# A change to a kernel

A Trainium2 kernel in Tile. Each change is traced through the code before it is run; then its result is given, and at the end why.

## The inputs

From the reference program:

~~~python
D_MODEL = 2048
BATCH = 1
SEQ = 512
DEPTH = 1
H_A = 8
DQK_A = 128
DV_A = 256
D_A = H_A * DV_A
QK_A = H_A * DQK_A
CHUNK = 64
CONV_K = 4
H_B = 16
D_NOPE = 128
D_ROPE = 64
D_HQK = D_NOPE + D_ROPE
D_VB = 128
D_B = H_B * D_VB
Q_LORA = 512
KV_LORA = 512
Q_BLOCK = 128
ROPE_THETA = 10000.0
EPS = 1e-6
NEG_INF = -1e30
SPLIT_SIZES = (QK_A, QK_A, D_A, D_A, H_A, H_A, D_A, Q_LORA, KV_LORA, D_ROPE, D_B, D_MODEL, D_MODEL)
N_IN = sum(SPLIT_SIZES)
kernel_name = "hybrid_mlstm_mla_gated_block"
_drawn_inputs = setup_inputs
def setup_inputs(seed: int = 0) -> dict:
    key = jax.random.key(seed)
    ks = jax.random.split(key, 16)
    f32 = jnp.float32
    def nrm(k, shape, scale):
        return jax.random.normal(k, shape, f32) * scale
    x = nrm(ks[0], (BATCH, SEQ, D_MODEL), 1.0)
    positions = (jax.random.randint(ks[1], (BATCH, 1), 0, 1024, dtype=jnp.int32)
                 + jnp.arange(SEQ, dtype=jnp.int32)[None, :])
    norm_g = 1.0 + nrm(ks[2], (DEPTH, D_MODEL), 0.02)
    w_in = nrm(ks[3], (DEPTH, D_MODEL, N_IN), D_MODEL ** -0.5)
    kb1, kb2 = jax.random.split(ks[4])
    gate_bias = jnp.concatenate([nrm(kb1, (DEPTH, H_A), 0.1),
                                 jnp.linspace(3.0, 6.0, H_A, dtype=f32)[None, :] + nrm(kb2, (DEPTH, H_A), 0.1)], axis=-1)
    conv_w = nrm(ks[5], (DEPTH, CONV_K, 2 * QK_A), CONV_K ** -0.5)
    mlstm_norm_g = 1.0 + nrm(ks[6], (DEPTH, D_A), 0.02)
    w_a = nrm(ks[7], (DEPTH, D_A, D_MODEL), D_A ** -0.5)
    q_lat_g = 1.0 + nrm(ks[8], (DEPTH, Q_LORA), 0.02)
    kv_lat_g = 1.0 + nrm(ks[9], (DEPTH, KV_LORA), 0.02)
    w_uq = nrm(ks[10], (DEPTH, Q_LORA, H_B * D_HQK), Q_LORA ** -0.5)
    w_ukv = nrm(ks[11], (DEPTH, KV_LORA, H_B * (D_NOPE + D_VB)), KV_LORA ** -0.5)
    q_norm_g = 1.0 + nrm(ks[12], (DEPTH, D_HQK), 0.02)
    k_norm_g = 1.0 + nrm(ks[13], (DEPTH, D_HQK), 0.02)
    w_b = nrm(ks[14], (DEPTH, D_B, D_MODEL), D_B ** -0.5)
    w_out = nrm(ks[15], (DEPTH, D_MODEL, D_MODEL), D_MODEL ** -0.5)
    return {"x": x, "positions": positions, "norm_g": norm_g, "w_in": w_in, "gate_bias": gate_bias,
            "conv_w": conv_w, "mlstm_norm_g": mlstm_norm_g, "w_a": w_a, "q_lat_g": q_lat_g,
            "kv_lat_g": kv_lat_g, "w_uq": w_uq, "w_ukv": w_ukv, "q_norm_g": q_norm_g,
            "k_norm_g": k_norm_g, "w_b": w_b, "w_out": w_out}
def setup_inputs(seed=0):
    import zlib
    import numpy as np
    out = dict(_drawn_inputs(seed))
    spreads = {}
    factors = {'norm_g': 7.557,
     'mlstm_norm_g': 8.0,
     'q_lat_g': 8.0,
     'kv_lat_g': 8.0,
     'q_norm_g': 8.0,
     'k_norm_g': 8.0}
    for name, (base, spread) in spreads.items():
        noise = np.random.default_rng([zlib.crc32(name.encode()), seed]).standard_normal(out[name].shape)
        drawn = base * np.exp(spread * noise) if base else spread * noise
        out[name] = __import__('jax').numpy.asarray(drawn.astype(out[name].dtype))
    for name, factor in factors.items():
        out[name] = (out[name] * factor).astype(out[name].dtype)
    return out
~~~

## The kernel

This version passes the check below. Parts that the changes do not touch are left out, as marked.

~~~python
import math
from contextlib import ExitStack
from itertools import chain
import numpy as np
import concourse.bass as bass
import concourse.tile as tile
from concourse import mybir
from concourse._compat import with_exitstack
F32 = mybir.dt.float32
F32R = mybir.dt.float32r
BF16 = mybir.dt.bfloat16
I32 = mybir.dt.int32
AF = mybir.ActivationFunctionType
ALU = mybir.AluOpType
AX = mybir.AxisListType
P = 128
S = 512
T = S // P
D = 2048
KD = D // P
EPS = 1e-6
MASKED = -1e30
H_A, DK_A, DV_A = 8, 128, 256
H_B, DN, DR, DVB = 16, 128, 64, 128
DHQ = DN + DR
LORA = 512
KL = LORA // P
OFF_QA, OFF_KA, OFF_VA, OFF_OA, OFF_IF, OFF_ZA = 0, 1024, 2048, 4096, 6144, 6160
OFF_C, OFF_ZB, OFF_GA, OFF_GB = 8208, 9296, 11344, 13392
NB_RAW, NB_W, NB_L, NB_A, NB_B, NB_HEAD, NB_T, NB_ACC, NB_AUX = 4, 3, 2, 15, 12, 17, 6, 5, 3
NB_X, NB_RING, NB_HI, NB_LO = 5, 8, 3, 2
KEYS_AHEAD, ATTN_STEP, MLSTM_STEP, OUT_AHEAD, RELOAD_STEP = 8000, 7800, 6000, 10000, 4000
EARLY = {"lat", "c", "gz", "vh", "vl", "rope", "rk"}
@with_exitstack
def hybrid_kernel(
    ctx: ExitStack,
    tc: tile.TileContext,
    x, positions, norm_g, w_in, gate_bias, conv_w, mlstm_norm_g, w_a,
    q_lat_g, kv_lat_g, w_uq, w_ukv, q_norm_g, k_norm_g, w_b, w_out,
    ident_c, tri_c, mask_c, freq_c,
    out,
):
    nc = tc.nc
    V, A, G, PE, SP = nc.vector, nc.scalar, nc.gpsimd, nc.tensor, nc.sync
    cst = ctx.enter_context(tc.tile_pool(name="cst", bufs=1))
    sp = ctx.enter_context(tc.tile_pool(name="sp", bufs=4))
    tp = ctx.enter_context(tc.tile_pool(name="tp", bufs=NB_T))
    pa = ctx.enter_context(tc.tile_pool(name="pa", bufs=NB_ACC, space=bass.MemoryType.PSUM))
    pb = ctx.enter_context(tc.tile_pool(name="pb", bufs=NB_AUX, space=bass.MemoryType.PSUM))
    dp = ctx.enter_context(tc.tile_pool(name="dp", bufs=1, space=bass.MemoryType.DRAM))
    cst.tile([P, 168], F32, tag="pad", name="pad")
    pools = {}
    def open_pool(name, side="left"):
        guard = tc.tile_pool(name=name, bufs=1, side=side, reuse_waits="tile")
        pools[name] = (guard, guard.__enter__())
        return pools[name][1]
    def close_pool(name):
        pools.pop(name)[0].__exit__(None, None, None)
    uid = [0]
    def nm(s):
        uid[0] += 1
        return f"{s}_{uid[0]}"
    def const(shape, dt, name):
        return cst.tile(shape, dt, tag=name, name=name)
    big_pool = []
    def big(shape, dt, name):
        p, n = big_pool[name in EARLY and len(big_pool) > 1]
        return p.tile(shape, dt, tag="big", name=nm(name), bufs=n)
    def tmp(n, name, dt=F32):
        return tp.tile([P, 516], dt, tag="tmp", name=nm(name))[:, :n]
    def small(shape, name, bufs=None):
        return sp.tile(shape, F32, tag=name, name=nm(name), bufs=bufs)
    def acc():
        return pa.tile([P, 512], F32, tag="acc", name=nm("acc"))
    def aux():
        return pb.tile([P, 512], F32, tag="aux", name=nm("aux"))
    def f32(ap):
        return ap.bitcast(F32)
    def split(dst_hi, dst_lo, src):
        A.copy(dst_hi, src)
        return V.tensor_tensor(dst_lo, src, f32(dst_hi), ALU.subtract)
    def split_scaled(dst_hi, dst_lo, src, scale):
        A.activation(dst_hi, src, AF.Copy, scale=scale)
        V.scalar_tensor_tensor(dst_lo, src, scale, f32(dst_hi), ALU.mult, ALU.subtract)
    def mm3(ps, lh, ll, rh, rl, start, stop):
        PE.matmul(ps, lh, rh, start=start, stop=False)
        PE.matmul(ps, lh, rl, start=False, stop=False)
        PE.matmul(ps, ll, rh, start=False, stop=stop)
    def rsqrt(dst, a, n):
        y = small([P, n], "rs_y")
        t = small([P, n], "rs_t")
        G.tensor_tensor(y, a, mhalf[:, :n], ALU.pow)
        G.tensor_tensor(t, a, y, ALU.mult)
        G.tensor_tensor(t, t, y, ALU.mult)
        G.tensor_scalar(t, t, -0.5, 1.5, ALU.mult, ALU.add)
        G.tensor_tensor(dst, t, y, ALU.mult)
    loads = [None]
    wpool = [None]
    low = [None]
    def behind_weights():
        return tc.issue_after(low[0].ins)
    def load_w(src, col, width, kn, first=0):
        per = max(1, 512 // width)
        hi = lo = None
        for i in range(kn):
            k = (i + first) % kn
            if k % per == 0:
                wp = wpool[0]
                raw = wp.tile([P, per, width], F32, tag="raw", name=nm("raw"), bufs=NB_RAW)
                loads[0] = SP.dma_start(
                    raw,
                    src[k * P:(k + per) * P, col:col + width].rearrange("(r p) c -> p r c", p=P),
                )
                hi = wp.tile([P, per, width], F32R, tag="whi", name=nm("whi"), bufs=NB_W)
                lo = wp.tile([P, per, width], F32R, tag="wlo", name=nm("wlo"), bufs=NB_L)
                low[0] = split(hi, lo, raw)
            yield hi[:, k % per, :], lo[:, k % per, :]
    later = []
    def run_later():
        if later:
            later.pop(0)()
    def proj_tok(weights, width, lhs, kn, evac):
        ps = [acc() for _ in range(T)]
        for k, (wh, wl) in enumerate(weights):
            lh, ll = lhs(k)
            for t in range(T):
                mm3(ps[t][:, :width], lh[:, t * P:(t + 1) * P], ll[:, t * P:(t + 1) * P], wh, wl,
                    k == 0, k == kn - 1)
            run_later()
            if k < kn - 1:
                yield T * 3 * width
# ... lines 132 to 134 left out
    def proj_ch(weights, nsub, rhs, kn, evac):
        ps = [acc() for _ in range(nsub)]
        for k, (wh, wl) in enumerate(weights):
            rh, rl = rhs(k)
            for s in range(nsub):
                mm3(ps[s], wh[:, s * P:(s + 1) * P], wl[:, s * P:(s + 1) * P], rh, rl,
                    k == 0, k == kn - 1)
            run_later()
            if k < kn - 1:
                yield nsub * 3 * S
        for s in range(nsub):
            evac(s, ps[s])
        yield nsub * 3 * S
    def drain(gen):
        for _ in gen:
            pass
    def weave(main, filler):
        for want in main:
            while want > 0:
                got = next(filler, None)
                if got is None:
                    break
                want -= got
    sap = open_pool("sap")
    h8p = open_pool("h8p", "right")
    hp = open_pool("hp", "right")
    wpool[0] = open_pool("wpc")
    x_in = {}
    def load_x(k):
        x_in[k] = tmp(512, "xr").rearrange("p (t c) -> p t c", t=T)
        SP.dma_start(x_in[k], x[0, :, k * P:(k + 1) * P].rearrange("(t p) c -> p t c", p=P))
    load_x(0)
    ident = const([P, P], F32, "ident")
    SP.dma_start(ident, ident_c)
    ng = const([P, KD], F32, "ng")
    SP.dma_start(ng, norm_g.rearrange("o (k p) -> p (o k)", p=P))
    hT = {}
    ssx = const([P, KD, T], F32, "ssx")
    junk = const([P, 512], BF16, "junk")
    H8 = KD // 2
    hN, a11, sh, sl, whole = {}, [], [], [], {}
    def make_h(k):
# ... lines 177 to 180 left out
        hi = hp.tile([P, S], F32R, tag=f"hh{k}", name=nm("hh"))
        lo = hp.tile([P, S], F32R, tag=f"hl{k}", name=nm("hl"))
# ... lines 183 to 185 left out
        if half == 0:
            whole[j] = sap.tile([P, 2, S], F32, tag=f"sh{j}", name=nm("hn"))
# ... lines 188 to 190 left out
    def get_h(k):
        if k + 2 < KD and k + 2 not in hT:
            load_x(k + 2)
        if k + 1 < KD and k + 1 not in hT:
            make_h(k + 1)
        return hT[k]
    load_x(1)
    make_h(0)
    wg_raw = const([P, KD, 16], F32, "wg_raw")
    cq_d = [dp.tile([P, 2, 512], F32, tag=f"cq{i}", name=f"cq{i}") for i in range(2)]
    ckv_d = [dp.tile([P, 2, 512], F32, tag=f"ckv{i}", name=f"ckv{i}") for i in range(2)]
    misc = const([P, T, 80], F32, "misc")
    def evac_c(g):
        def evac(t, ps):
            q, kv = cq_d[t // 2][:, t % 2, :], ckv_d[t // 2][:, t % 2, :]
            cc = tmp(368, "cc")
            A.copy(cc, ps)
            if g == 0:
                A.dma_start(q[:, 0:368], cc)
            elif g == 1:
                A.dma_start(q[:, 368:512], cc[:, 0:144])
                A.dma_start(kv[:, 0:224], cc[:, 144:368])
            else:
                A.dma_start(kv[:, 224:512], cc[:, 0:288])
                V.tensor_copy(misc[:, t, :], ps[:, 288:368])
        return evac
    def load_c(col, gates):
        wp, n = wpool[0], 352 if gates else 368
        for k in range(KD):
            raw = wp.tile([P, 384], F32, tag="raw", name=nm("raw"), bufs=NB_RAW - 1)
            loads[0] = SP.dma_start(raw[:, :n], w_in[k * P:(k + 1) * P, col:col + n])
            hi = wp.tile([P, 384], F32R, tag="whi", name=nm("whi"), bufs=NB_W)
            lo = wp.tile([P, 384], F32R, tag="wlo", name=nm("wlo"), bufs=NB_L)
            split(hi[:, :n], lo[:, :n], raw[:, :n])
            if gates:
                split(hi[:, 352:368], lo[:, 352:368], wg_raw[:, k, :])
            yield hi[:, :368], lo[:, :368]
    drain(proj_tok(load_c(OFF_C, False), 368, get_h, KD, evac_c(0)))
    mhalf = const([P, 32], F32, "mhalf")
    G.memset(mhalf, -0.5)
# ... lines 231 to 238 left out
    def spread_r():
        ps = aux()
        for t in range(T):
            dg = tmp(P, "diag")
            V.tensor_scalar(dg, ident, r[:, t:t + 1], None, ALU.mult)
            PE.matmul(ps[:, t * P:(t + 1) * P], ones, dg, start=True, stop=True)
        A.copy(rB, ps)
    htop_d = [dp.tile([P, 2, S], F32, tag=f"ht{k}", name=f"ht{k}") for k in range(H8)]
    def build(j):
        f = whole[j]
        def normal():
            V.tensor_tensor(f, f, rB.unsqueeze(1).broadcast_to([P, 2, S]), ALU.mult)
        def parts():
            a = sap.tile([P, 2, 256], F32R, tag=f"a11_{j}", name=nm("a11"))
            b = tmp(512, "a21", F32R).rearrange("p (a c) -> p a c", a=2)
            for dst, n in ((a, 0), (b, 256)):
                split(dst[:, 0, :], dst[:, 1, :], f[:, 0, n:n + 256])
                SP.dma_start(htop_d[j][:, :, n:n + 256], f32(dst))
            hi = h8p.tile([P, S], F32R, tag=f"h8h{j}", name=nm("h8h"))
            lo = h8p.tile([P, S], F32R, tag=f"h8l{j}", name=nm("h8l"))
            split(hi, lo, f[:, 1, :])
            a11.append(a)
            hN[H8 + j] = (hi, lo)
        sums = []
        def combine():
            a, b = tmp(512, "s12"), tmp(512, "s34")
            s1, s2, s3, s4 = a[:, 0:256], a[:, 256:512], b[:, 0:256], b[:, 256:512]
            V.tensor_tensor(s1, f[:, 0, 256:512], f[:, 1, 256:512], ALU.add)
            V.tensor_tensor(s3, f[:, 0, 0:256], f[:, 0, 256:512], ALU.subtract)
            V.tensor_tensor(s2, s1, f[:, 0, 0:256], ALU.subtract)
            V.tensor_tensor(s4, f[:, 1, 0:256], s2, ALU.subtract)
            sums.extend((a, b))
        def split_sums():
            hi = sap.tile([P, 4, 256], F32R, tag=f"sh{j}", name=nm("sh"))
            lo = sap.tile([P, 4, 256], F32R, tag=f"sl{j}", name=nm("sl"))
            for n, src in enumerate(sums):
                src = src.rearrange("p (a c) -> p a c", a=2)
                split(hi[:, 2 * n:2 * n + 2, :], lo[:, 2 * n:2 * n + 2, :], src)
            sh.append(hi)
            sl.append(lo)
# ... lines 279 to 293 left out
    cw = const([P, KD, 4], F32, "cw")
# ... lines 295 to 310 left out
    for _ in proj_tok(load_c(OFF_C + 368, False), 368, get_h, KD, evac_c(1)):
# ... lines 312 to 345 left out
    v_d = [[dp.tile([P, T, 512], F32, tag=f"v{n}{i}", name=f"v{n}{i}") for n in "hl"] for i in range(4)]
    o_d, z_d, ga_g, gb_g = [
        [dp.tile([P, T, 512], F32, tag=f"{n}{i}", name=f"{n}{i}") for i in range(4)] for n in ("od", "zd", "gga", "ggb")]
    def tanh_out(dst):
        def done(t, src, inner):
            o = src if inner else tmp(512, "ot")
            A.activation(o, src, AF.Tanh, scale=0.5)
            A.dma_start(dst[:, t, :], o)
        return done
    def silu_out(dst):
        def done(t, src, inner):
            o = tmp(512, "ot")
            A.activation(o, src, AF.Tanh, scale=0.5)
            V.scalar_tensor_tensor(o, o, 1.0, src, ALU.add, ALU.mult)
            A.dma_start(dst[:, t, :], o)
        return done
    def split_out(dst):
        def done(t, src, inner):
            hi, lo = tmp(512, "oh", F32R), tmp(512, "ol", F32R)
            split(hi, lo, src)
            A.dma_start(dst[0][:, t, :], f32(hi))
            A.dma_start(dst[1][:, t, :], f32(lo))
        return done
    def strassen(jobs, comb):
        count = [0]
        def load(src, row, col, ring):
            if ring:
                q = count[0] % NB_RING
                count[0] += 1
                raw = st["rra" if q < NB_RING - 1 else "rrb"].tile([P, 2, 512], F32, tag=f"rr{q}", name=nm("rr"))
            else:
                raw = st["rx"].tile([P, 2, 512], F32, tag="rx", name=nm("rx"), bufs=NB_X)
            SP.dma_start(raw, src[row:row + 256, col:col + 512].rearrange("(r p) c -> p r c", p=P))
            return raw
        half = H8 * P
        def prep(c, p, j):
            src, col = c["src"], c["col"]
            x, ring = c["x"], c["ring"]
            row = j * 256
            def minus(dst, a, b):
                V.tensor_tensor(dst, a, b, ALU.subtract)
            if p == 0:
# ... lines 388 to 400 left out
        def part(c, p, j):
            w = c["ring"][1 if p in (3, 4) else 2, j] if p in (3, 4, 5) else c["x"][j]
            hi = st["wh"].tile([P, 2, 512], F32R, tag="sthi", name=nm("wh"), bufs=NB_HI)
            lo = st["wl"].tile([P, 2, 512], F32R, tag="stlo", name=nm("wl"), bufs=NB_LO)
            split(hi, lo, w)
            c["w"] = c.get("w", []) + [(hi, lo)]
# ... lines 407 to 429 left out
        def finish(c, p):
            ps, outs = c["ps"], c["outs"]
            def keep(name, src):
                c[name] = st["s15"].tile([P, 2, 512], F32, tag=name, name=nm(name))
                later.extend(lambda i=i: A.copy(c[name][:, i, :], src[i]) for i in range(2))
            def summed(i, t, n, a, b, op):
                o = tmp(512, "co")
                V.tensor_tensor(o, a, b, op)
                outs[n](t, o, True)
# ... lines 439 to 454 left out
        for src, col, outs in jobs:
# ... lines 456 to 470 left out
    def comb_h(p, k):
        while len(a11 if p == 0 else sh) <= k:
            run_later()
        if p == 0:
            return a11[k][:, 0, :], a11[k][:, 1, :]
        if p in (5, 6):
            n = slice((p - 5) * 256, (p - 4) * 256)
            return tuple(x[:, n] for x in hN[H8 + k])
        n = {1: 0, 2: 1, 3: 3, 4: 2}[p]
        return sh[k][:, n, :], sl[k][:, n, :]
    STP = ("rra", "rx", "wl", "wh", "rrb", "s15")
    st = {n: open_pool(n, "right") for n in STP}
    jobs = []
    for off, dst, kind in ((OFF_OA, o_d, tanh_out), (OFF_ZA, z_d, silu_out), (OFF_GA, ga_g, tanh_out),
                           (OFF_GB, gb_g, tanh_out), (OFF_VA, v_d, split_out)):
# ... lines 486 to 492 left out
    def rope_setup():
# ... lines 494 to 499 left out
        MAGIC = 12582912.0
# ... lines 501 to 503 left out
        rest = math.pi / 2
        parts = []
        for _ in range(4):
# ... lines 507 to 514 left out
        SC = [2.7557319e-06, -1.9841270e-04, 8.3333333e-03, -1.6666667e-01]
        CC = [-2.7557319e-07, 2.4801587e-05, -1.3888889e-03, 4.1666667e-02, -0.5]
# ... lines 517 to 549 left out
        def rope_tables(g, tab):
            ta, tb = tab[:, 0], tab[:, 1]
            g1 = g[:, 0:32].unsqueeze(1).broadcast_to([P, T, 32])
            g2 = g[:, 32:64].unsqueeze(1).broadcast_to([P, T, 32])
            G.tensor_tensor(ta[:, :, 0:32], cos_t, g1, ALU.mult)
            G.tensor_tensor(ta[:, :, 32:64], cos_t, g2, ALU.mult)
            V.scalar_tensor_tensor(tb[:, :, 0:32], sin_t, -1.0, g2, ALU.mult, ALU.mult)
            G.tensor_tensor(tb[:, :, 32:64], sin_t, g1, ALU.mult)
            return ta, tb
# ... lines 559 to 573 left out
    def early():
        for i, (src, gain) in enumerate(((cq_d, qlg), (ckv_d, kvlg))):
            lats.append(latent(i, src, gain))
            next(lats[i])
        yield
        for _ in rope_setup():
            yield
        for lat in lats:
            next(lat)
            yield
    lats, side = [], None
    last = 28 * len(jobs) - 9
    for n, _ in enumerate(strassen(jobs, comb_h)):
# ... lines 587 to 591 left out
        if side is not None:
            for _ in range(2):
                next(side, None)
    while later:
        run_later()
    drain(side)
    for n in reversed(STP):
        close_pool(n)
    big_pool[0] = (open_pool("bpb"), NB_B)
    htp = open_pool("htp", "right")
    for k in range(H8):
        ht = htp.tile([P, 2, S], F32R, tag=f"ht{k}", name=nm("ht"))
        SP.dma_start(f32(ht), htop_d[k])
        hN[k] = (ht[:, 0, :], ht[:, 1, :])
    def load_h(col):
        return load_w(w_in, col, 256, KD, first=H8)
    def get_n(k):
        return hN[(k + H8) % KD]
    gb_d = [dp.tile([P, 2, S], F32, tag=f"gb{p}", name=f"gb{p}") for p in range(8)]
    ga_d = [dp.tile([P, 2, S], F32, tag=f"ga{p}", name=f"ga{p}") for p in range(8)]
    def pair_proj(p, c):
        qn = big([P, T, 2, DN], F32, "qn")
        qr = tmp(512, "qr").rearrange("p (t u f) -> p t u f", t=T, u=2)
        ss = small([P, 2, T, 2], "ss")
        def evac_q(t, ps):
            pv = ps.rearrange("p (u f) -> p u f", u=2)
            A.copy(qn[:, t], pv[:, :, 0:DN])
            V.tensor_copy(qr[:, t], pv[:, :, DN:DHQ])
            for u in range(2):
                A.activation(junk[:, :DHQ], pv[:, u, :], AF.Square, accum_out=ss[:, 0, t, u:u + 1])
        yield from proj_tok(load_w(w_uq, p * 384, 384, KL), 384, lambda k: latT[0][k], KL, evac_q)
        kn = big([P, T, 2, DN], F32, "kn")
        vh = big([P, T, 2, DVB], F32R, "vh")
        vl = big([P, T, 2, DVB], F32R, "vl")
        def evac_kv(t, ps):
            pv = ps.rearrange("p (u w f) -> p u w f", u=2, w=2)
            V.tensor_copy(kn[:, t], pv[:, :, 0, :])
            split(vh[:, t], vl[:, t], pv[:, :, 1, :])
            for u in range(2):
                A.activation(junk[:, :DN], pv[:, u, 0, :], AF.Square, accum_out=ss[:, 1, t, u:u + 1])
        yield from proj_tok(load_w(w_ukv, p * 512, 512, KL), 512, lambda k: latT[1][k], KL, evac_kv)
        ms = small([P, 2, T, 2], "ms")
        V.tensor_tensor(ss[:, 1], ss[:, 1], ssr.unsqueeze(2).broadcast_to([P, T, 2]), ALU.add)
# ... lines 635 to 638 left out
        G.tensor_scalar(srq, rs[:, 0], DHQ ** -0.5, None, ALU.mult)
        qro = tmp(512, "qro").rearrange("p (t u f) -> p t u f", t=T, u=2)
        qrt = tmp(512, "qrt").rearrange("p (t u f) -> p t u f", t=T, u=2)
        def ub(tab):
            return tab.unsqueeze(2).broadcast_to([P, T, 2, tab.shape[-1]])
# ... lines 644 to 646 left out
        G.tensor_tensor(qro, qro, qrt, ALU.add)
        krs = tmp(512, "krs").rearrange("p (t u f) -> p t u f", t=T, u=2)
        G.tensor_tensor(krs, ub(krope), rs[:, 1].unsqueeze(3).broadcast_to([P, T, 2, DR]), ALU.mult)
        G.tensor_tensor(kn, kn, rs[:, 1].unsqueeze(3).broadcast_to([P, T, 2, DN]), ALU.mult)
        c.update(qn=qn, kn=kn, vh=vh, vl=vl, qro=qro, krs=krs, srq=srq)
    def pair_gate(p, c):
        gz = c["gz"] = big([P, 2, S], F32, "gz")
        def evac(s, ps):
            th = tmp(512, "th")
            A.activation(th, ps, AF.Tanh, scale=0.5)
            V.scalar_tensor_tensor(gz[:, s, :], th, 1.0, ps, ALU.add, ALU.mult)
        yield from proj_ch(load_h(OFF_ZB + p * 256), 2, get_n, KD, evac)
    def halves(u):
        return slice(u * 64, u * 64 + 64), slice(64 - u * 64, 128 - u * 64)
    def rope_operands(c):
# ... lines 662 to 669 left out
        for u in range(2):
            own, other = halves(u)
            G.memset(f32(lo[other, u, :]), 0.0)
            split(q[own, u, :], q[other, u, :], ps["qro"][own])
            split(hi[own, u, :], lo[own, u, :], ps["krs"][own])
            G.tensor_copy(hi[other, u, :], f32(hi[own, u, :]))
    def transposed(src, scale, name):
        ps = aux()
        for t in range(T):
            PE.transpose(ps[:, t * P:(t + 1) * P], src(t), ident)
        o = big([P, 2, S], F32R, name)
        if scale is None:
            split(o[:, 0, :], o[:, 1, :], ps)
        else:
            split_scaled(o[:, 0, :], o[:, 1, :], ps, scale)
        return o
    def scores(c, u, i):
# ... lines 687 to 699 left out
        V.tensor_tensor(nmx, nmx, sc, ALU.mult)
        pr = h[i] = tmp(512, "pr")
        l = small([P, 1], "l")
        A.activation(pr[:, :n], ps[:, :n], AF.Exp, bias=nmx, scale=sc, accum_out=l)
        V.reciprocal(l, l)
        V.tensor_scalar(pr[:, :n], pr[:, :n], l, None, ALU.mult)
    def probs_t(c, u, i):
# ... lines 707 to 718 left out
        na = min(2, i + 1)
        split(pt_a[0][:, 0:na, ib], pt_a[1][:, 0:na, ib], pv[:, 0:na, :])
        if i >= 2:
            nb = i - 1
            ob = slice(i * P - 256, i * P - 256 + P)
            split(pt_b[:, 0, 0:nb, ob], pt_b[:, 1, 0:nb, ob], pv[:, 2:2 + nb, :])
    def values(p, c, u):
        pt_a, pt_b = c[u]["pa"], c[u]["pb"]
        po = aux()
        for j in range(T):
            if j < 2:
                s0 = j * P
                rh, rl = pt_a[0][:, j, s0:], pt_a[1][:, j, s0:]
            else:
                s0 = 256
                rh, rl = pt_b[:, 0, j - 2, :], pt_b[:, 1, j - 2, :]
            mm3(po[:, s0:], c["vh"][:, j, u, :], c["vl"][:, j, u, :], rh, rl, j == 0, j == T - 1)
        go = tmp(512, "go")
        V.tensor_tensor(go, po, c["gz"][:, u, :], ALU.mult)
        SP.dma_start(gb_d[p][:, u, :], go)
    def pair_attn(p, c):
        for u in range(2):
            c[u] = dict(
                qnT=transposed(lambda t: c["qn"][:, t, u, :], gqn[:, 0:1], "qnT"),
                knT=transposed(lambda t: c["kn"][:, t, u, :], gkn[:, 0:1], "knT"),
            )
            if u == 0:
                rope_operands(c)
        yield KEYS_AHEAD
        for step in ("S00 S01", "X00 S02", "X01 S03", "X02 S10", "X03 S11", "O0 X10 S12", "X11 S13", "X12", "X13", "O1"):
            for w in step.split():
                u = int(w[1])
                if w[0] == "S":
                    scores(c, u, int(w[2]))
                elif w[0] == "X":
                    probs_t(c, u, int(w[2]))
                else:
                    drain(gates[p] or ())
                    values(p, c, u)
            yield ATTN_STEP
    nT = const([P, S], F32R, "nT")
    G.memset(f32(nT), 0.0)
# ... lines 761 to 766 left out
    def mlstm_gates():
        gt = small([P, T, 16], "gt", bufs=1)
        for t in range(T):
            V.scalar_tensor_tensor(gt[:, t, :], misc[:, t, 64:80], r[:, t:t + 1], gbias, ALU.mult, ALU.add)
        fp, ip = gt[:, :, 8:16], gt[:, :, 0:8]
        e = small([P, T, 8], "lg_e", bufs=1)
        V.scalar_tensor_tensor(e, fp, -1.0, fp, ALU.mult, ALU.max)
        A.activation(e, e, AF.Exp, scale=-1.0)
        zq = small([P, T, 8], "lg_z", bufs=1)
        V.tensor_scalar(zq, e, 2.0, None, ALU.add)
        V.reciprocal(zq, zq)
        V.tensor_tensor(zq, zq, e, ALU.mult)
        wq = small([P, T, 8], "lg_w", bufs=1)
        V.tensor_tensor(wq, zq, zq, ALU.mult)
        V.tensor_scalar(e, wq, 1.0 / 17.0, None, ALU.mult)
# ... lines 782 to 787 left out
        yield 6000
        lfT = tmp(512, "lfT")[:8, :]
        iT = tmp(512, "iT")[:8, :]
        mT = tmp(512, "mT")[:8, :]
        ps = aux()
        ps2 = aux()
# ... lines 794 to 797 left out
        V.tensor_copy(iT, ps2[:8, :])
        yield 3000
        V.tensor_tensor_scan(mT, lfT, iT, 0.0, ALU.add, ALU.max)
        ps = aux()
        for t in range(T):
            PE.matmul(ps[:8, t * P:(t + 1) * P], lf[:, t, :], tri, start=True, stop=True)
        V.tensor_tensor(iT, mT, ps[:8, :], ALU.subtract)
        split(nT[0:8, :], nT[32:40, :], iT)
        yield 4000
        ps = aux()
        lff = lf.rearrange("p t h -> p (t h)")
        PE.matmul(ps[:, 0:32], tri, lff, start=True, stop=True)
        PE.matmul(ps[:, 32:64], ones, lff, start=True, stop=True)
        for t in range(T):
            PE.transpose(ps[:, 64 + 8 * t:72 + 8 * t], mT[:, t * P:(t + 1) * P], ident[:8, :8])
        gs = const([P, T, 8], F32, "gs")
        V.tensor_copy(gs.rearrange("p t h -> p (t h)"), ps[:, 32:64])
        A.activation(emm.rearrange("p t h -> p (t h)"), ps[:, 64:96], AF.Exp, scale=-1.0)
        for j in range(T):
            V.tensor_tensor(ab[:, j, j, :], ip[:, j, :], ps[:, 8 * j:8 * j + 8], ALU.subtract)
            for i in range(j + 1, T):
                V.tensor_tensor(ab[:, j, i, :], ab[:, j, i - 1, :], gs[:, i - 1, :], ALU.add)
    cs = [dict() for _ in range(8)]
    first = pair_gate(0, cs[0])
    weave(chain(*lats), first)
    drain(first)
    drain(pair_proj(0, cs[0]))
    second = pair_gate(1, cs[1])
    weave(mlstm_gates(), second)
    drain(second)
    gates = [None, None] + [pair_gate(p, cs[p]) for p in range(2, 8)]
    for p in range(8):
        proj = pair_proj(p + 1, cs[p + 1]) if p < 7 else iter(())
        weave(pair_attn(p, cs[p]), chain(gates[p] or (), proj, *gates[max(2, p + 1):p + 3]))
        drain(proj)
        cs[p] = None
    close_pool("bpb")
    close_pool("bpa")
    big_pool[:] = [(open_pool("bph"), NB_HEAD)]
    def conv_qk(p, base, blk, res):
        def evac(s, ps):
            k = blk + 2 * p + s
            xp = tmp(516, "xp")
            G.memset(xp[:, 0:3], 0.0)
            A.copy(xp[:, 3:515], ps)
            o = big([P, 2, S], F32R, "qkT")
            cv = tmp(512, "cv")
            th = tmp(512, "th")
            def taps(j0, j1):
                for j in range(j0, j1):
                    V.scalar_tensor_tensor(cv, xp[:, j:j + S], cw[:, k, j:j + 1], cv, ALU.mult, ALU.add)
            def first():
                V.tensor_scalar(cv, xp[:, 3:515], cw[:, k, 3:4], None, ALU.mult)
                taps(0, 1)
            def second():
                taps(1, 3)
                A.activation(th, cv, AF.Tanh, scale=0.5)
            def third():
                V.scalar_tensor_tensor(cv, th, 1.0, cv, ALU.add, ALU.mult)
                A.copy(o[:, 0, :], cv)
            def fourth():
                V.tensor_tensor(o[:, 1, :], cv, f32(o[:, 0, :]), ALU.subtract)
            later.extend((first, second, third, fourth))
            res.append(o)
        yield from proj_ch(load_h(base + p * 256), 2, get_n, KD, evac)
    def head_load(h, c):
        cols = slice((h % 2) * 256, (h % 2 + 1) * 256)
        vh = c["vh"] = big([P, T, 288], F32R, "vh")
        G.memset(f32(vh[:, :, 256:257]), 1.0)
        G.memset(f32(vh[:, :, 257:258]), 0.0)
        SP.dma_start(f32(vh[:, :, 0:256]), v_d[h // 2][0][:, :, cols])
        yield
        vl = c["vl"] = big([P, T, 288], F32R, "vl")
        G.memset(f32(vl[:, :, 256:258]), 0.0)
        SP.dma_start(f32(vl[:, :, 0:256]), v_d[h // 2][1][:, :, cols])
        yield
        to = big([P, T, 256], F32, "to")
        SP.dma_start(to, o_d[h // 2][:, :, cols])
        yield
        og = c["og"] = big([P, T, 256], F32, "og")
        SP.dma_start(og, z_d[h // 2][:, :, cols])
        yield
        yield
        yield
        with behind_weights():
            V.scalar_tensor_tensor(og, to, 1.0, og, ALU.add, ALU.mult)
    def head_mlstm(h, c):
        qT, kT, vh, vl = (c[n] for n in ("qT", "kT", "vh", "vl"))
        pn = aux()
        PE.matmul(pn, pick[:, h:h + 1].broadcast_to([P, P]), nT, start=True, stop=True)
        wd_a = big([P, 2, S], F32, "wda")
        wd_b = big([P, 2, 256], F32, "wdb")
        pt_a = [big([P, 2, S], F32R, "sta") for _ in range(2)]
        pt_b = big([P, 2, 2, 256], F32R, "stb")
        def dst(j):
            if j < 2:
                return wd_a[:, j, j * P:], pt_a[0][:, j, j * P:], pt_a[1][:, j, j * P:]
            o = (j - 2) * P
            return wd_b[:, j - 2, o:], pt_b[:, 0, j - 2, o:], pt_b[:, 1, j - 2, o:]
        for j in range(T):
            wd, sh, sl = dst(j)
            n = S - j * P
            V.tensor_scalar(wd[:, 0:P], pn[:, j * P:(j + 1) * P], ab[:, j, j, h:h + 1], None, ALU.max)
            for i in range(j, T):
                o = (i - j) * P
                A.activation(wd[:, o:o + P], wd[:, 0:P] if i == j else pn[:, i * P:(i + 1) * P], AF.Exp,
                             bias=ab[:, j, i, h:h + 1], scale=-1.0)
            G.affine_select(wd[:, 0:P], wd[:, 0:P], [[1, P]], ALU.is_ge, 0.0, base=0, channel_multiplier=-1)
            ps = aux()
            jb = slice(j * P, (j + 1) * P)
            i0 = min(j * P, 256)
            mm3(ps[:, i0:], kT[:, 0, jb], kT[:, 1, jb], qT[:, 0, i0:], qT[:, 1, i0:], True, True)
            V.scalar_tensor_tensor(wd, ps[:, j * P:], 0.25 * DK_A ** -0.5, wd, ALU.mult, ALU.mult)
            split(sh, sl, wd)
            yield MLSTM_STEP
        num = big([P, T, 288], F32, "num")
        ss = small([P, T], "ssn")
        for i in range(T):
            ps = aux()
            for j in range(i + 1):
                _, sh, sl = dst(j)
                o = slice((i - j) * P, (i - j + 1) * P)
                mm3(ps[:, :258], sh[:, o], sl[:, o], vh[:, j, 0:258], vl[:, j, 0:258], j == 0, j == i)
            A.copy(num[:, i, 0:258], ps[:, :258])
            A.activation(junk[:, :256], ps[:, :256], AF.Square, accum_out=ss[:, i:i + 1])
            yield MLSTM_STEP
        den = small([P, T], "den")
        V.scalar_tensor_tensor(den, num[:, :, 256], -1.0, num[:, :, 256], ALU.mult, ALU.max)
        V.tensor_tensor(den, den, emm[:, :, h], ALU.max)
        V.reciprocal(den, den)
        ms = small([P, T], "msn")
        V.tensor_tensor(ms, ss, den, ALU.mult)
        V.scalar_tensor_tensor(ms, ms, 1.0 / DV_A, den, ALU.mult, ALU.mult)
        V.tensor_scalar(ms, ms, EPS, None, ALU.add)
        rs = small([P, T], "rsn")
        rsqrt(rs, ms, T)
        G.tensor_tensor(rs, rs, den, ALU.mult)
        c.update(num=num, rs=rs)
    def head_scale(h, c):
        num, rs, og = (c[n] for n in ("num", "rs", "og"))
        with behind_weights():
            for t in range(T):
                V.scalar_tensor_tensor(og[:, t, :], num[:, t, 0:256], rs[:, t:t + 1], og[:, t, :], ALU.mult, ALU.mult)
    def head_out(h, c):
        for s in range(2):
            ps = aux()
            for t in range(T):
                PE.transpose(ps[:, t * P:(t + 1) * P], c["og"][:, t, s * P:(s + 1) * P], ident)
            go = tmp(512, "go")
            A.activation(go, ps, AF.Copy, scale=mgh[:, 2 * h + s:2 * h + s + 1])
            SP.dma_start(ga_d[h][:, s, :], go)
        hs[h] = None
    def pair_qk(p):
        qs, ks = [], []
        yield from conv_qk(p, OFF_QA, 0, qs)
        yield from conv_qk(p, OFF_KA, 8, ks)
        for u in range(2):
            hs[2 * p + u].update(qT=qs[u], kT=ks[u])
    hs = [dict() for _ in range(H_A)]
    drain(pair_qk(0))
    while later:
        run_later()
    drain(head_load(0, hs[0]))
    def reload(src, pool, dst):
        for p in range(8):
            for s in range(2):
                g = pool.tile([P, 2, S], F32R, tag="g", name=nm("g"), bufs=16)
                SP.dma_start(f32(g[:, 1, :]), src[p][:, s, :])
                split(g[:, 0, :], g[:, 1, :], f32(g[:, 1, :]))
                dst.append((g[:, 0, :], g[:, 1, :]))
                yield RELOAD_STEP
    def lazily(g, rest):
        def get(k):
            while k >= len(g):
                next(rest)
            return g[k]
        return get
    u_t = []
    def out_b(d):
        u = up.tile([P, T, 512], F32, tag=f"u{d}", name=f"u{d}")
        SP.dma_start(u, gb_g[d])
        u_t.append(u)
        def evac(t, ps):
            V.scalar_tensor_tensor(u[:, t, :], u[:, t, :], 1.0, ps, ALU.add, ALU.mult)
        yield from proj_tok(load_w(w_b, d * 512, 512, KD), 512, get_gb, KD, evac)
    def heads():
        for h in range(H_A):
            ahead = head_load(h + 1, hs[h + 1]) if h + 1 < H_A else iter(())
            for n, want in enumerate(head_mlstm(h, hs[h])):
                next(ahead, None)
                if h and n == 2:
                    head_scale(h - 1, hs[h - 1])
                if h and n == 4:
                    head_out(h - 1, hs[h - 1])
                yield want
            drain(ahead)
            if h % 2:
                yield None
        yield OUT_AHEAD
        head_scale(H_A - 1, hs[H_A - 1])
        yield OUT_AHEAD
        head_out(H_A - 1, hs[H_A - 1])
    filler = pair_qk(1)
    done = 0
    for want in heads():
        if want is not None:
            weave([want], filler)
            continue
        done += 1
        if done < 4:
            drain(filler)
            while later:
                run_later()
            if done < 3:
                filler = pair_qk(done + 1)
            else:
                close_pool("htp")
                close_pool("h8p")
                gp = open_pool("gp", "right")
                up = open_pool("up", "right")
                gB = []
                get_gb = lazily(gB, reload(gb_d, gp, gB))
                filler = out_b(0)
    drain(filler)
    close_pool("bph")
    g2p = open_pool("g2p")
    for d in range(1, 4):
        drain(out_b(d))
    gA = []
    get_ga = lazily(gA, reload(ga_d, g2p, gA))
    yT = {}
    def transpose_y(k):
        ps = aux()
        for t in range(T):
            PE.transpose(ps[:, t * P:(t + 1) * P], u_t[k // 4][:, t, (k % 4) * P:(k % 4 + 1) * P], ident)
        y = gp.tile([P, 2, S], F32R, tag="g", name=nm("y"), bufs=16)
        split(y[:, 0, :], y[:, 1, :], ps)
        yT[k] = (y[:, 0, :], y[:, 1, :])
    for d in range(4):
        th = g2p.tile([P, T, 512], F32, tag="gate", name=nm("gate"), bufs=1)
        SP.dma_start(th, ga_g[d])
        def evac_a(t, ps, th=th, u=u_t[d]):
            V.scalar_tensor_tensor(th[:, t, :], th[:, t, :], 1.0, ps, ALU.add, ALU.mult)
            V.tensor_tensor(u[:, t, :], u[:, t, :], th[:, t, :], ALU.add)
        drain(proj_tok(load_w(w_a, d * 512, 512, KD), 512, get_ga, KD, evac_a))
        later.extend(lambda k=k: transpose_y(k) for k in range(4 * d, 4 * d + 4))
    def get_y(k):
        while k not in yT:
            run_later()
        return yT[k]
    for c0, width in ((0, 512), (512, 512), (1024, 512), (1536, 256), (1792, 256)):
        nb = slice(c0, c0 + width)
        def evac_out(t, ps, nb=nb):
            xo = tmp(nb.stop - nb.start, "xo")
            SP.dma_start(xo, x[0, t * P:(t + 1) * P, nb])
            V.scalar_tensor_tensor(xo, ps, 0.25, xo, ALU.mult, ALU.add)
            SP.dma_start(out[0, t * P:(t + 1) * P, nb], xo)
        drain(proj_tok(load_w(w_out, c0, width, KD), width, get_y, KD, evac_out))
    for name in ("g2p", "wp", "up", "gp"):
        close_pool(name)
_INS = ["x", "positions", "norm_g", "w_in", "gate_bias", "conv_w", "mlstm_norm_g", "w_a",
        "q_lat_g", "kv_lat_g", "w_uq", "w_ukv", "q_norm_g", "k_norm_g", "w_b", "w_out"]
_STACKED = {"w_in", "w_a", "w_uq", "w_ukv", "w_b", "w_out"}
def _constants():
    theta = np.float32(-math.log(10000.0)) * np.arange(0, DR, 2, dtype=np.float32) / np.float32(DR)
    freq = np.exp(theta.astype(np.float64)).astype(np.float32)
    i = np.arange(P)
    return {
        "ident_c": np.eye(P, dtype=np.float32),
        "tri_c": (i[:, None] <= i[None, :]).astype(np.float32),
        "mask_c": np.where(i[None, :] <= i[:, None], 0.0, MASKED).astype(np.float32),
        "freq_c": freq[None, :],
    }
def kernel(**inputs):
    import concourse.bacc as _bacc
    from concourse.bass_utils import run_bass_kernel_spmd as _run
    nc = _bacc.Bacc("TRN2", target_bir_lowering=False, num_devices=1, dynamic_dma_scratch_size=1024)
    arrays, args = {}, []
    for name in _INS:
# ... lines 1077 to 1079 left out
        arrays[f"in_{name}"] = a
    arrays.update({f"in_{n}": a for n, a in _constants().items()})
    for name, a in arrays.items():
        args.append(nc.dram_tensor(name, a.shape, mybir.dt.from_np(a.dtype), kind="ExternalInput").ap())
    args.append(nc.dram_tensor("out_0", (1, S, D), F32, kind="ExternalOutput").ap())
    with tile.TileContext(nc) as tc:
        hybrid_kernel(tc, *args)
    r = _run(nc, [arrays], core_ids=[0])
    return r.results[0]["out_0"]
~~~

## The check

Each version is built for the chip and then run in the instruction-level simulator with its race detector on. The run must end, and the outputs must be finite and agree with the reference within bounds. A version can fail by a data race, a semaphore race, a deadlock, NaN or inf, wrong values, a read of memory that it has not written, or a refusal by the build. The simulator fills memory that was never written with NaN and refuses most reads of bytes that still belong to an earlier tile. Tile gives a tile its slot at its first write; tiles of one tag take their slots in the order in which the code first writes them, while other ready work may be reordered; a deadlock over slots is found when the kernel is built.

## Change 1, to the kernel above

~~~diff
--- before.py
+++ after.py
@@ -29,7 +29,7 @@
 OFF_C, OFF_ZB, OFF_GA, OFF_GB = 8208, 9296, 11344, 13392
 NB_RAW, NB_W, NB_L, NB_A, NB_B, NB_HEAD, NB_T, NB_ACC, NB_AUX = 4, 3, 2, 15, 12, 17, 6, 5, 3
 NB_X, NB_RING, NB_HI, NB_LO = 5, 8, 3, 2
-KEYS_AHEAD, ATTN_STEP, MLSTM_STEP, OUT_AHEAD, RELOAD_STEP = 8000, 7800, 6000, 10000, 4000
+KEYS_AHEAD, ATTN_STEP, MLSTM_STEP, OUT_AHEAD, G_AHEAD, CONV_WAIT = 8000, 7800, 6000, 10000, 6, 8
 EARLY = {"lat", "c", "gz", "vh", "vl", "rope", "rk"}
 @with_exitstack
 def hybrid_kernel(
@@ -834,29 +834,32 @@
     close_pool("bpb")
     close_pool("bpa")
     big_pool[:] = [(open_pool("bph"), NB_HEAD)]
-    def conv_qk(p, base, blk, res):
+    def conv_qk(p, base, blk, res, wait):
         def evac(s, ps):
             k = blk + 2 * p + s
             xp = tmp(516, "xp")
             G.memset(xp[:, 0:3], 0.0)
             A.copy(xp[:, 3:515], ps)
             o = big([P, 2, S], F32R, "qkT")
-            cv = tmp(512, "cv")
-            th = tmp(512, "th")
+            b = []
             def taps(j0, j1):
                 for j in range(j0, j1):
-                    V.scalar_tensor_tensor(cv, xp[:, j:j + S], cw[:, k, j:j + 1], cv, ALU.mult, ALU.add)
+                    V.scalar_tensor_tensor(b[0], xp[:, j:j + S], cw[:, k, j:j + 1], b[0], ALU.mult, ALU.add)
             def first():
-                V.tensor_scalar(cv, xp[:, 3:515], cw[:, k, 3:4], None, ALU.mult)
-                taps(0, 1)
+                b.extend((tmp(512, "cv"), tmp(512, "th")))
+                with behind_weights():
+                    V.tensor_scalar(b[0], xp[:, 3:515], cw[:, k, 3:4], None, ALU.mult)
+                    taps(0, 1)
             def second():
                 taps(1, 3)
-                A.activation(th, cv, AF.Tanh, scale=0.5)
+                A.activation(b[1], b[0], AF.Tanh, scale=0.5)
             def third():
-                V.scalar_tensor_tensor(cv, th, 1.0, cv, ALU.add, ALU.mult)
-                A.copy(o[:, 0, :], cv)
+                V.scalar_tensor_tensor(b[0], b[1], 1.0, b[0], ALU.add, ALU.mult)
+                A.copy(o[:, 0, :], b[0])
             def fourth():
-                V.tensor_tensor(o[:, 1, :], cv, f32(o[:, 0, :]), ALU.subtract)
+                V.tensor_tensor(o[:, 1, :], b[0], f32(o[:, 0, :]), ALU.subtract)
+            if s == 0:
+                later.extend([lambda: None] * wait)
             later.extend((first, second, third, fourth))
             res.append(o)
         yield from proj_ch(load_h(base + p * 256), 2, get_n, KD, evac)
@@ -947,28 +950,33 @@
             A.activation(go, ps, AF.Copy, scale=mgh[:, 2 * h + s:2 * h + s + 1])
             SP.dma_start(ga_d[h][:, s, :], go)
         hs[h] = None
-    def pair_qk(p):
-        qs, ks = [], []
-        yield from conv_qk(p, OFF_QA, 0, qs)
-        yield from conv_qk(p, OFF_KA, 8, ks)
+    def block_qk(n, wait=CONV_WAIT):
+        p, res = n // 2, []
+        yield from conv_qk(p, *((OFF_KA, 8) if n % 2 else (OFF_QA, 0)), res, wait)
         for u in range(2):
-            hs[2 * p + u].update(qT=qs[u], kT=ks[u])
+            hs[2 * p + u]["kT" if n % 2 else "qT"] = res[u]
     hs = [dict() for _ in range(H_A)]
-    drain(pair_qk(0))
-    while later:
-        run_later()
+    for n in range(3):
+        drain(block_qk(n, 0))
     drain(head_load(0, hs[0]))
     def reload(src, pool, dst):
-        for p in range(8):
-            for s in range(2):
-                g = pool.tile([P, 2, S], F32R, tag="g", name=nm("g"), bufs=16)
-                SP.dma_start(f32(g[:, 1, :]), src[p][:, s, :])
-                split(g[:, 0, :], g[:, 1, :], f32(g[:, 1, :]))
-                dst.append((g[:, 0, :], g[:, 1, :]))
-                yield RELOAD_STEP
+        g = []
+        def fetch():
+            p, n = divmod(len(g), 2)
+            g.append(pool.tile([P, 2, S], F32R, tag="g", name=nm("g"), bufs=16))
+            SP.dma_start(f32(g[-1][:, 1, :]), src[p][:, n, :])
+        for _ in range(G_AHEAD):
+            fetch()
+        yield
+        for k in range(KD):
+            if len(g) < KD:
+                fetch()
+            split(g[k][:, 0, :], g[k][:, 1, :], f32(g[k][:, 1, :]))
+            dst.append((g[k][:, 0, :], g[k][:, 1, :]))
+            yield
     def lazily(g, rest):
         def get(k):
-            while k >= len(g):
+            while k + 1 >= len(g) and len(g) < KD:
                 next(rest)
             return g[k]
         return get
@@ -985,43 +993,44 @@
             ahead = head_load(h + 1, hs[h + 1]) if h + 1 < H_A else iter(())
             for n, want in enumerate(head_mlstm(h, hs[h])):
                 next(ahead, None)
-                if h and n == 2:
+                if h and n == 4:
                     head_scale(h - 1, hs[h - 1])
-                if h and n == 4:
+                if h and n == 6:
                     head_out(h - 1, hs[h - 1])
                 yield want
             drain(ahead)
-            if h % 2:
-                yield None
-        yield OUT_AHEAD
+            yield None
+        for _ in range(2):
+            yield OUT_AHEAD
         head_scale(H_A - 1, hs[H_A - 1])
-        yield OUT_AHEAD
+        for _ in range(2):
+            yield OUT_AHEAD
         head_out(H_A - 1, hs[H_A - 1])
-    filler = pair_qk(1)
+    filler = block_qk(3)
     done = 0
     for want in heads():
         if want is not None:
             weave([want], filler)
             continue
         done += 1
-        if done < 4:
+        if done < 5:
             drain(filler)
-            while later:
-                run_later()
-            if done < 3:
-                filler = pair_qk(done + 1)
-            else:
-                close_pool("htp")
-                close_pool("h8p")
-                gp = open_pool("gp", "right")
-                up = open_pool("up", "right")
-                gB = []
-                get_gb = lazily(gB, reload(gb_d, gp, gB))
-                filler = out_b(0)
+            filler = block_qk(done + 3, CONV_WAIT if done < 4 else 0)
+        elif done == 5:
+            drain(filler)
+            close_pool("htp")
+            close_pool("h8p")
+            gp = open_pool("gp", "right")
+            up = open_pool("up", "right")
+            gB = []
+            rest = reload(gb_d, gp, gB)
+            next(rest)
+            get_gb = lazily(gB, rest)
+            filler = chain(out_b(0), out_b(1))
     drain(filler)
     close_pool("bph")
     g2p = open_pool("g2p")
-    for d in range(1, 4):
+    for d in range(2, 4):
         drain(out_b(d))
     gA = []
     get_ga = lazily(gA, reload(ga_d, g2p, gA))
~~~

### Trace

1. The hunks in the diff's order.
 - Constants: `RELOAD_STEP` goes; `G_AHEAD` = 6 and `CONV_WAIT` = 8 come.
 - `conv_qk`: takes `wait`; `cv` and `th` (tag "tmp", 6 slots) are created inside `first`; `first` goes under `behind_weights()`; no-op entries are put in `later`.
 - `pair_qk` becomes `block_qk(n)`, one q or k block. Three blocks run up front, and the drain of `later` is removed.
 - `reload`: DMAs run six tiles ahead of the splits (tag "g", 16 slots). `lazily` asks for one tile beyond `k`.
 - `heads`: `head_scale` moves to n == 4 and `head_out` to n == 6. `yield None` comes after every head, and there are four `OUT_AHEAD` yields.
 - Main loop: one block per head, pools switched at done == 5, and `out_b(0)` and `out_b(1)` chained as filler.

2. Names. The printed uses of `RELOAD_STEP` are only in the old `reload`. `b`, `xp`, `o`, `k` are locals of each `evac` call, so the delayed closures keep their own. `first` fills `b` before `second` indexes it, since `later.pop(0)` is first in, first out. Operands and engines of the conv are as before, all in SBUF.

3. Is q and k of head 0 written before `head_mlstm(0)` reads it, now that the drain of `later` is gone? `proj_ch` calls `run_later()` once per k, 16 per block. With wait 0 a block leaves 2 × 4 = 8 entries. Block 0's eight run in block 1's first eight trips, block 1's in block 2's. Block 2's eight remain, but they are pair 1's q, for head 2. Heads 0 and 1 are served.

4. The steady state. Block n leaves 8 no-ops + 8 = 16 entries, and block n+1 makes 16 calls, the last after k = 15 and before its own `evac`. So `later` is empty when the next entries are appended. At done = 2 block 4 is drained, so block 3's k has been written before head 2. At done = 4 block 6 is drained, so block 5's k precedes head 4. Dictionary entries `hs[...]["kT"]` are set when the drain resumes the generator after its last yield, also before the head starts.

5. The last block is the delicate one. Block 7 is made at done = 4 with wait 0 and drained at done = 5, leaving 8 entries, with no conv block behind it. Head 6 reads its output. Between lies head 5, whose `head_mlstm` yields 4 + 4 = 8 times 6000. A trip of `out_b(0)` yields 4·3·512 = 6144, so `weave([want], filler)` advances one trip per yield: 8 trips, 8 `run_later()` calls. The eighth runs the `fourth` of s = 1 before head 6 begins. This closes; lines 132 to 134 of `proj_tok` are left out but lie after these trips.

6. Can the 17 "big" slots deadlock? Count tiles whose last use is still to come, in code order; `qkT` counts from `third`.
 - Head 0 enters with q0, q1, k0, k1, vh, vl, og = 7. j = 0 adds `wda` and two `sta`: 10, then vh1: 11. After j = 1 `wda` is dead. vl1 and q2 bring 12, `wdb` and `stb` 14, to1 15. After j = 3 `wdb`, q0, k0 are finished: 12; og1, q3, `num` make 15. It ends with q1, k1, og0, num0, vh1, vl1, og1, q2, q3 = 9.
 - Head 1 with the later scale: 9 + 3 = 12, vh2 13, then 12, vl2 13, `wdb`/`stb` 15, to2 16. After j = 3: 13, og2 14, num1 15. n = 4 frees num0; k2 comes at n = 5 (trip 10): 15. n = 6 frees to2 and og0; k3 at n = 7: 14. It ends at 9 again, and heads 2 to 4 repeat it.
 - Head 5 differs, since block 7 has no waits and one trip is made per yield: k6 is written at n = 2, when to6 has made 16. That is 17, exactly the slots. The next first write, og6, follows j = 3, after which `wdb`, q5, k5 are dead: 14 + 1.
 So no first write finds all slots held by tiles that need a later instruction.

7. The tmp slots. `xp` of both halves stays live until trips 9 and 13, with `cv` and `th` of one half, and `go` from `head_out`: at most 5 of 6. The next block's `xp` are written after trip 15, when the older ones are dead. `behind_weights()` names a low-part split already traced on VectorE, so the edge points backwards in program order and forms no cycle.

8. `reload`. The first `next(rest)` issues six DMAs and splits nothing; the next fetches tile 6, splits tile 0. `divmod(len(g), 2)` is taken before the append, so tile 15 is `src[7][:, 1]`. Tiles 0 to 15 are each fetched before their split. `get(0)` runs until `dst` holds 2; at 16 `len(g) < KD` stops, so the generator never raises StopIteration. For `ga`, whose generator is not started beforehand, the first `next` only fetches and the loop goes on. There are 16 tiles for 16 slots, and the later `y` tiles come after `out_b(3)` has last read gB.

9. Is `h` still read after `close_pool("htp")` at done = 5? Block 7 is the last `get_n` user and is drained two lines above. The DMAs into `gp` on the SP queue must wait for its matmuls, but the weight DMAs those need were issued earlier on SP, so no circular wait arises.

10. Space. `out_b(1)` now writes u1 while `bph` is open; with only u0 and u1 of `up` counted, 17·4608 + 16·4096 + 2·8192 = 160256 bytes. The later phase that already fits holds g2p (16·4096 + 8192), gp and four u: 172032 bytes. The other open pools are alike. If `up` is reserved whole at opening, nothing changes from before.

11. Is `head_scale(h - 1)` fed? `rs` and `num` are set when head h − 1 finishes; `og` was multiplied at n = 6 of head h − 2's loop, or in the drained load for head 0. `head_out` follows at n = 6, and `hs[h - 1]` becomes None only there. For head 7 the scale and out come in order after the loop. The `ga_d` writes are traced before `get_ga` fetches them.

12. The PSUM demand: `out_b` takes 4 of 5 "acc" buffers, as each `proj_tok` did, and the evacuation of `out_b(0)` is traced before `out_b(1)` writes. `head_out`'s aux comes at n = 6, when `pn` is dead.

13. Weighing: no fault remains. The riskiest access is head 6's read of block 7's kT; it is closed by the eight yields of head 5 against eight `later` entries, with the slot count reaching 17 of 17 there. The forecast is that the check is passed.

Verdict before the run: it passes the check (chance of passing: 85 in 100).

### Result

The version passed the check. It also gave the right result on a Trainium2 chip.

## Why change 1 passed

A near version read memory that it had not written, or went out of bounds:

~~~text
RuntimeError: Attempt to read data for sbuf tensor qkT_2833_14665 (id: 2390) accessed memory that's potentially conflicting with
  - vh_2785_14387 (line 68, id: 2353)
~~~

From that version to this one:

~~~diff
--- before.py
+++ after.py
@@ -1016,5 +1016,5 @@
         if done < 5:
             drain(filler)
-            filler = block_qk(done + 3)
+            filler = block_qk(done + 3, CONV_WAIT if done < 4 else 0)
         elif done == 5:
             drain(filler)
~~~

The riskiest place is block 7, the k block of heads 6 and 7. It is drained at `done == 5`, and no conv block follows it to run its `later` entries. Only `out_b(0)` runs them, during head 5.

Head 5 yields eight times 6000. A trip of `out_b(0)` yields 4·3·512 = 6144, so each yield gives one trip and one `run_later()`: eight calls. `CONV_WAIT if done < 4 else 0` gives block 7 no no-ops, so its entries number two times four, eight. The last one runs before head 6 begins.

The near version passed `block_qk(done + 3)`, so `wait` was 8 for block 7 too, making 16 entries. Head 5's eight calls then consume only no-ops. Head 6's first `mm3` on `kT` is traced ahead of `third` and `fourth`, which write `o`. The message fits: a read of `qkT_2833_14665` meets bytes of `vh_2785_14387`. It names no head, but the `nm` counter does: from head 5's `vh`, made at n = 0 of head 4, to block 7's first `qkT` the printed code calls `nm` 48 times, and 2833 − 2785 = 48, so the tile read is head 6's kT.

The deciding rule comes from the code's FIFO counts and the check's statement that a tile gets its slot at its first write and that another tile's bytes may not be read. The chip run was right for this version; no chip run of the near version is shown.

The trace in hindsight. Step 5 decided it: eight entries against eight calls, which the near version's sixteen entries broke. Steps 3 and 4 set up the counts, and step 6's slot counts (15, 16, then 17 of 17 in head 5) recount correctly.

One slip, in step 9: "drained two lines above" is false for `close_pool("htp")`, since `drain(filler)` stands directly above it; the order claimed holds.

Step 10's sums, 160256 and 172032, add up, but "The other open pools are alike" is a guess, since the opening of `wp` is not printed. Step 12's evacuation order rests on left-out lines of `proj_tok`. The build and the pass settle the space and slot-deadlock doubts.

To carry over. When writes are delayed through a work queue and an explicit drain is removed, count entries against queue calls up to the first reader, above all for the last producer, whose successor makes fewer calls per step.
